# A change to a kernel

A Trainium2 kernel in raw Bass. Each change is traced through the code before it is run; then its result is given, and at the end why.

## The inputs

From the reference program:

~~~python
D_MODEL = 1024
BATCH = 1
SEQ = 512
DEPTH = 2
GRID_W = 64
MIX_WIDTH = 2 * D_MODEL
FOURIER_WIDTH = MIX_WIDTH // 2
N_FOURIER_GROUPS = 4
FOURIER_GROUP = FOURIER_WIDTH // N_FOURIER_GROUPS
ATTN_WIDTH = MIX_WIDTH - FOURIER_WIDTH
HEAD_DIM = 128
N_Q_HEADS = ATTN_WIDTH // HEAD_DIM
N_KV_HEADS = 2
Q_PER_KV = N_Q_HEADS // N_KV_HEADS
KV_WIDTH = N_KV_HEADS * HEAD_DIM
Q_BLOCK = 128
ROPE_THETA = 10000.0
ROPE_AXIS_DIM = HEAD_DIM // 2
RNN_WIDTH = MIX_WIDTH
N_RNN_BLOCKS = 16
RNN_BLOCK = RNN_WIDTH // N_RNN_BLOCKS
CONV_WIDTH = 4
CONV_LEFT = 2
RG_LRU_C = 8.0
NORM_EPS = 1e-6
EVEN_IN_WIDTH = 2 * FOURIER_WIDTH + ATTN_WIDTH + 2 * KV_WIDTH + ATTN_WIDTH
EVEN_SPLITS = (FOURIER_WIDTH,
               2 * FOURIER_WIDTH,
               2 * FOURIER_WIDTH + ATTN_WIDTH,
               2 * FOURIER_WIDTH + ATTN_WIDTH + KV_WIDTH,
               2 * FOURIER_WIDTH + ATTN_WIDTH + 2 * KV_WIDTH)
DEPTH_2 = 1
CHUNK = 64
EPS = 1e-6
GDN_HEADS = 8
GDN_DK = 128
def setup_inputs(seed=0):
    out = dict(first_inputs(seed))
    for name, value in second_inputs(seed + 1).items():
        if name != "x":
            out[name + "_2"] = value
    return out
def setup_inputs(seed=0):
    import zlib
    import numpy as np
    out = dict(_drawn_inputs(seed))
    spreads = {}
    factors = {'q_gain': 8.0,
     'k_gain': 4.675,
     'gate_a_b': 8.0,
     'gate_x_b': 5.785,
     'gdn_out_norm_w_2': 3.96,
     'hgrn_out_norm_w_2': 2.722,
     'norm_xattn_w_2': 5.196,
     'norm_mem_w_2': 5.15,
     'router_group_b_2': 64.0,
     'router_expert_b_2': 30.743,
     'final_norm_w_2': 7.628,
     'norm_ffn_w_2': 8.0}
    for name, (base, spread) in spreads.items():
        noise = np.random.default_rng([zlib.crc32(name.encode()), seed]).standard_normal(out[name].shape)
        drawn = base * np.exp(spread * noise) if base else spread * noise
        out[name] = jnp.asarray(drawn.astype(out[name].dtype))
    for name, factor in factors.items():
        out[name] = (out[name] * factor).astype(out[name].dtype)
    return out
~~~

## The kernel

This version passes the check below. Parts that the changes do not touch are left out, as marked.

~~~python
from contextlib import ExitStack
import numpy as np
import concourse.bass as bass
from concourse import mybir
F32 = mybir.dt.float32
F32R = mybir.dt.float32r
I32 = mybir.dt.int32
U32 = mybir.dt.uint32
ACT = mybir.ActivationFunctionType
ALU = mybir.AluOpType
AX = mybir.AxisListType
P = 128
SEQ = 512
NT = SEQ // P
D = 1024
KD = D // P
HD = 128
EPS = 1e-6
BIG = 1e30
GROUPS, GROUP = 4, 256
NQ, NKV = 8, 2
# ... lines 22 to 38 left out
def constants():
    out = {}
    c = np.arange(GROUP)
    ang = 2.0 * np.pi * ((c[:, None] * c[None, :]) % GROUP) / GROUP
# ... lines 43 to 51 stand in the diff
    col = (s % grid_w).astype(np.float32)[:, None] * inv[None, :]
    cos = np.concatenate([np.cos(row), np.cos(row), np.cos(col), np.cos(col)], 1)
    sin = np.concatenate([-np.sin(row), np.sin(row), -np.sin(col), np.sin(col)], 1)
    out["c_rope"] = np.stack([cos, sin]).astype(np.float32)
    i, j = np.arange(P)[:, None], np.arange(P)[None, :]
    same = lambda w: i // w == j // w
    masks = [
# ... lines 59 to 61 left out
        np.where(i <= j, 0.0, -BIG),
        np.where(i > j, 0.0, BIG),
# ... lines 64 to 69 left out
        np.ones((P, P)),
        np.broadcast_to(j, (P, P)),
# ... lines 72 to 76 left out
def build(nc, io):
    ctx = ExitStack()
    sems = {}
    REUSED = {
# ... lines 81 to 98 left out
        "xa_av": ("at_av", NQ),
        "xa_exp": ("at_exp", NQ * NT),
        "xa_pT": ("at_pT", NQ * NT),
        "xa_hi": ("at_hi", NQ),
# ... lines 103 to 129 stand in the diff
        "picked2": ("x_in1", 32),
        "picked3": ("x_in2", 32),
        "e_in4": ("x_in3", 48),
        "mem_in": ("gain_in", 32),
# ... lines 134 to 151 left out
    def after(name, n):
        return sem(name), (REUSED[name][1] + n if name in REUSED else n)
    def sem(name):
        if name in REUSED:
            name = REUSED[name][0]
        if name not in sems:
            sems[name] = ctx.enter_context(nc.semaphore(name))
        return sems[name]
# ... lines 160 to 174 left out
    def view(name, region, shape, dtype=F32, at=0):
        return nc.alloc_sbuf_tensor_at(name, shape, dtype, offset=regions + region * REG + at)
# ... lines 177 to 189 left out
    psum = [ctx.enter_context(nc.psum_tensor(f"bank{b}", [P, 512], F32)) for b in range(8)]
# ... lines 191 to 199 left out
    units, panels = [], []
# ... lines 201 to 209 left out
    def panel(srcs, evac, nj=4):
# ... lines 211 to 243 left out
    pn = {}
# ... lines 245 to 269 left out
    pn["xv"] = [panel(wcol(io["xattn_wkv_2"][0], D + c), "A", nj=MEM // P) for c in (0, 512)]
    pn["xq"] = [panel(wcol(io["xattn_wq_2"][0], c), "A") for c in (0, 512)]
    pn["xo"] = [panel(wcol(io["xattn_wo_2"][0], c), "D") for c in (0, 512)]
    resid = view("resid", 0, [P, NT, D])
    hT_hi, hT_lo = view("hT_hi", 1, [P, KD, SEQ], F32R), view("hT_lo", 2, [P, KD, SEQ], F32R)
    xs = view("xs", 3, [P, NT, D])
    prow = view("prow", 7, [P, 3, P], at=12288)
# ... lines 277 to 284 stand in the diff
    HC, HS = GROUP // 2, SEQ // 2
    ymixT = view("ymixT", 3, [P, KD, SEQ])
    fgate = view("fgate", 4, [P, KD, SEQ])
    mixf_hi, mixf_lo = view("mixf_hi", 5, [P, KD, SEQ], F32R), view("mixf_lo", 6, [P, KD, SEQ], F32R)
# ... lines 289 to 298 left out
    XC = 6
# ... lines 300 to 363 left out
    both = scratch("both", [P, NT, NE])
    before = scratch("before", [P, NT + 1, NE])
# ... lines 366 to 403 left out
    T0, T1, T2, T3 = 200, 232, 264, 296
    ABC, GG, BETA, NBETA, CUM, ECUM, EREST, SB, ELAST, PICK, DEC8 = 328, 392, 424, 456, 488, 520, 552, 584, 616, 648, 712
    qk_gain = small[:, ABC:ABC + 2 * HD].rearrange("p (k d) -> p k d", d=HD)
    def col(c, n=1):
        return small[:, c:c + n]
# ... lines 409 to 412 left out
    class Chain:
# ... lines 414 to 417 left out
            ins.then_inc(self.sem, 1)
        def wait(self):
            self.eng.wait_ge(self.sem, self.n)
        def link(self, ins):
# ... lines 422 to 431 stand in the diff
        slot = (len(units) + k) % RAW
        REUSED[f"e_in{k}"] = (f"raw_in{slot}", 16 * len(range(slot, len(units), RAW)))
    unit_free = {u["split"]: u["free"] for u in units}
    def tall_bank(p, j):
        return psum[4 + 2 * ((p - TALL) % 2) + j]
    def tall_end(p, j=1):
        return panels[p]["done"] + j + 1
    rows_at, feat_at = {}, {}
    r = f = 0
    for name, tiles, features in (("even", NT, KD), ("odd", NT, KD), ("final", NT, 0), ("mix", NT, KD), ("mem", MEM // P, KD),
# ... lines 442 to 460 left out
    def _(sp):
# ... lines 462 to 468 left out
        for u in units:
# ... lines 470 to 474 left out
            dst = raw[s][:]
            if u["src"].shape[1] == KD:
                dst = dst.rearrange("p k (h n) -> p (k h) n", h=2)
            sp.dma_start(dst, u["src"]).then_inc(sem(f"raw_in{s}"), 16)
# ... lines 479 to 525 left out
    def _(pool):
        def load(dst, src, name):
            pool.dma_start(dst, src).then_inc(sem(name), 16)
        def rows(r, k, src):
            n = src.shape[0]
            load(prow[r:r + n, k], src, "par_in")
# ... lines 532 to 542 left out
        rows(96, 1, io["gate_x_b"][0].rearrange("l r p -> (l r) p"))
        rows(0, 2, io["conv_w_2"][0].rearrange("l (r p) -> (l r) p", p=P))
        pool.wait_ge(sem("x_in3"), 16)
        pool.wait_ge(sem("raw_in1"), 16)
# ... lines 547 to 553 stand in the diff
        load(qk_gain[:, 0], io["q_gain"].to_broadcast([P, HD]), "gain_in")
        load(qk_gain[:, 1], io["k_gain"].to_broadcast([P, HD]), "gain_in")
        together(pool, 7)
        load(scan_mask[:], io["c_scan"], "late_in")
        load(out_norm[:, 0], io["gdn_out_norm_w_2"].to_broadcast([P, HD]), "late_in")
        load(out_norm[:, 1], io["hgrn_out_norm_w_2"].to_broadcast([P, HD]), "late_in")
        load(gdn_par[:, 0], io["gdn_a_log_2"].to_broadcast([P, HEADS]), "late_in")
        load(gdn_par[:, 1], io["gdn_dt_bias_2"].to_broadcast([P, HEADS]), "late_in")
        pool.wait_ge(sem("norm_rows"), at_row("odd", NT - 1))
        load(r_dram.rearrange("(t p) d -> p t d", p=P), resid[:], "resid_out")
        def gate_weights(blk):
            for g, w in enumerate(("gate_a_w", "gate_x_w")):
                load(gate_w[blk % 2][:, g], io[w][0][:, blk].rearrange("d c e -> c d e"), f"gates_in{blk % 2}")
# ... lines 567 to 590 left out
        def part(e, dst, level):
            return pool.tensor_tensor(dst, gs[e][2][:], m_level[level].unsqueeze(1).to_broadcast([P, 2, P]), ALU.mult)
        for n in range(0, 2 * HEADS, 4):
            for e in range(4):
                pool.wait_ge(sem("g_M"), 2 * (n + e) + 2)
                part(e, nm16[e][:, 1], 0).then_inc(sem("g_M16"), 1)
            for e in range(4):
                h, half = (n + e) // 2, e % 2
# ... lines 599 to 603 left out
                part(e, gs[e][0][:], 1).then_inc(sem("g_M32"), 1)
            for e in range(4):
                pool.wait_ge(*after("g_intra", n + e + 1))
                part(e, gs[e][1][:], 2).then_inc(sem("g_M64"), 1)
            for e in range(4):
                pool.wait_ge(sem("g_R4pe"), n + e + 1)
                part(e, nm16[e][:, 0], 3).then_inc(sem("g_M128"), 1)
# ... lines 611 to 615 left out
        pool.wait_ge(sem("panel_done"), last["done"] + last["nj"])
# ... lines 617 to 657 left out
    def _(pe):
        stage_n = [0]
        def stage(wait=True):
            stage_n[0] += 1
            if wait:
                together(pe, stage_n[0])
        def gemm(ps, act_in, feature, ntok=SEQ):
            for p in ps:
                pan = panels[p]
                if p >= 2:
                    old = panels[p - 2]
                    pe.wait_ge(sem("evac_act" if old["evac"] == "A" else "evac_dve"), old["at"] + old["nj"])
                for ui, m in enumerate(pan["units"]):
                    pe.wait_ge(sem("lo_done"), m + 1)
                    last_unit = ui == len(pan["units"]) - 1
                    wh, wl = w_hi[m % SPL], w_lo[m % SPL]
                    for j in range(pan["nj"]):
                        for k in range(4):
                            kk = 4 * ui + k
                            ah, al = act_in(kk)
                            first, last = kk == 0, last_unit and k == 3
                            if feature:
                                js = slice(j * P, j * P + P)
                                pairs = [(wh[:, k, js], ah), (wl[:, k, js], ah), (wh[:, k, js], al)]
                                out = psum[4 * (p % 2) + j][:, 0:ntok]
                            else:
                                js = slice(j * P, j * P + P)
                                pairs = [(ah[:, js], wh[:, k]), (ah[:, js], wl[:, k]), (al[:, js], wh[:, k])]
                                out = psum[4 * (p % 2) + j][:]
                            for x, (st, mv) in enumerate(pairs):
                                mm = pe.matmul(out, st, mv, start=first and x == 0, stop=last and x == 2)
                        if last_unit:
                            mm.then_inc(sem("panel_done"), 1)
                    if not last_unit:
                        mm.then_inc(sem("unit_used"), 1)
        def turn(name, t, fs):
            pe.wait_ge(sem("norm_rows"), at_row(name, t))
            for f in fs:
                tr = pe.transpose(norm_bank(name, f)[:, t * P:t * P + P], normed[name][:, t, f * P:f * P + P], ident)
                if t == NT - 1:
                    tr.then_inc(sem("norm_T"), 1)
        def norm(name, after_panels=None):
# ... lines 700 to 703 left out
            for half, p in enumerate(after_panels):
                pe.wait_ge(sem("evac_dve"), panels[p]["at"] + panels[p]["nj"])
                for t in range(NT - 1):
                    turn(name, t, range(4 * half, 4 * half + 4))
            turn(name, NT - 1, range(KD))
        def hT(k):
            return hT_hi[:, k], hT_lo[:, k]
        def hT_as_it_comes(name):
            there = set()
            def f(k):
# ... lines 714 to 716 left out
                return hT(k)
            return f
        stage()
        pe.wait_ge(sem("first_in"), 32)
        pe.transpose(psum[0][:, 0:KD], prow[0:KD, 0], ident[0:KD, 0:KD]).then_inc(sem("par_T"), 1)
        pe.wait_ge(sem("par_done"), 1)
# ... lines 723 to 755 stand in the diff
            g, h = i // 2, i % 2
            for k in range(2):
                mm = pe.matmul(psum[i][:], four_w[:, 2 * g + k, h * P:h * P + P], ymixT[:, 2 * g + k],
                               start=k == 0, stop=k == 1)
            mm.then_inc(sem("fw_done"), 1)
        stage(wait=False)
        pe.wait_ge(sem("fw_prod"), KD)
        gemm(pn["qkv"], hT, False)
        gemm(pn["a_gate"], hT, True)
        stage(wait=False)
        for t in range(NT):
            pe.wait_ge(sem("rope_done"), t + 1)
            for hg in range(3):
                i = 3 * t + hg
                if i in (0, 4):
                    done = panels[pn["a_gate"][i // 4]]
                    pe.wait_ge(sem("evac_act"), done["at"] + done["nj"])
                if i >= 8:
                    pe.wait_ge(sem("qkT_act"), i - 7)
                for h in range(4 * hg, min(4 * hg + 4, NQ + NKV)):
                    src = q_tok[:, t, h * HD:h * HD + HD] if h < NQ else kv_tok[:, t, (h - NQ) * HD:(h - NQ + 1) * HD]
# ... lines 777 to 815 left out
        stage(wait=False)
        norm("odd", pn["even_out"])
        stage(wait=False)
        def tall(p, act_in):
            old = panels[p - 2]
            pe.wait_ge(sem("evac_act" if old["evac"] == "A" else "evac_dve"), old["at"] + old["nj"])
# ... lines 822 to 832 left out
        def gates(blk):
            src = panels[pn["xr"][blk // 2]]
            pe.wait_ge(sem("evac_dve"), src["at"] + blk % 2 + 1)
# ... lines 836 to 848 left out
        stage(wait=False)
        def rnn_unit(o, u):
            if u == 0:
                if o == 0:
                    last = panels[pn["r_gate"][-1]]
                    pe.wait_ge(sem("evac_act"), last["at"] + last["nj"])
# ... lines 855 to 883 left out
        stage(wait=False)
# ... lines 885 to 897 left out
        def sums_of_decays():
            pe.wait_ge(*after("g_log", 1))
# ... lines 900 to 909 left out
        def bank(e, b):
            return psum[2 * e + b]
        def two(e, b, at, f, inc=None):
# ... lines 913 to 916 left out
        def two_T(e, b, at, f, inc=None):
# ... lines 918 to 959 left out
        stage(wait=False)
        last = panels[pn["qkv2"][-2]]
        pe.wait_ge(sem("evac_dve"), last["at"] + last["nj"])
# ... lines 963 to 965 left out
        pe.wait_ge(sem("evac_dve"), last["at"] + last["nj"])
# ... lines 967 to 1013 left out
        for t in range(NT):
            s_in = gstate[t % 2]
            ts = slice(t * P, t * P + P)
            if t:
                for h in range(HEADS):
# ... lines 1019 to 1022 left out
                    if h % 4 == 3:
                        mm.then_inc(sem("s_ws"), 1)
            for h in range(HEADS):
                if h % 4 == 0:
                    pe.wait_ge(*after("s_v", 2 * t + h // 4 + 1))
                    if t:
                        pe.wait_ge(*after("s_o", 2 * (t - 1) + h // 4 + 1))
# ... lines 1030 to 1041 left out
        def branch(b, w_panels):
# ... lines 1043 to 1045 left out
            for half in range(2):
                last = panels[(pn["og_" + b] + gate)[1 + half]]
                pe.wait_ge(sem("evac_act"), last["at"] + last["nj"])
# ... lines 1049 to 1063 left out
        stage(wait=False)
# ... lines 1065 to 1068 left out
        pe.wait_ge(sem("evac_act"), last["at"] + last["nj"])
# ... lines 1070 to 1108 left out
        stage(wait=False)
# ... lines 1110 to 1114 left out
        stage(wait=False)
        last = panels[pn["mix_out"][0]]
        pe.wait_ge(sem("evac_dve"), last["at"] + last["nj"])
# ... lines 1118 to 1129 left out
        pe.wait_ge(sem("evac_act"), last["at"] + last["nj"])
        norm("x")
        gemm(pn["xq"], hT_as_it_comes("x"), True)
        stage(wait=False)
        last = panels[pn["xq"][-1]]
        pe.wait_ge(sem("evac_act"), last["at"] + last["nj"])
# ... lines 1136 to 1169 left out
        stage(wait=False)
# ... lines 1171 to 1177 left out
        for half, p in enumerate(pn["xo"]):
            pe.wait_ge(sem("evac_dve"), panels[p]["at"] + panels[p]["nj"])
# ... lines 1180 to 1269 left out
    def _(act):
        stage_n = [0]
        next_hi = [0]
        def stage(wait=True):
            stage_n[0] += 1
            act.activation(mark_a[0:1, 0:1], mark_a[0:1, 1:2], ACT.Copy).then_inc(sem("act_stage"), 1)
            if wait:
                together(act, stage_n[0])
# ... lines 1278 to 1286 left out
        def gemm(ps, evac, ahead=SPL):
            for x, p in enumerate(ps):
                m0 = panels[p]["units"][0]
                hi_to(m0 + 2)
                if x and evac:
                    read(ps[x - 1], x - 1, evac)
                hi_to(m0 + len(panels[p]["units"]))
            if ahead:
                hi_to(next_hi[0] + 1)
            if evac:
                read(ps[-1], len(ps) - 1, evac)
            hi_to(panels[ps[-1]]["units"][-1] + 1 + ahead)
        def read(p, x, evac):
            for j in range(panels[p]["nj"]):
                act.wait_ge(sem("panel_done"), panels[p]["done"] + j + 1)
                ins = evac(x, j, psum[4 * (p % 2) + j])
                if panels[p]["evac"] == "A":
                    ins.then_inc(sem("evac_act"), 1)
        def to(dst, func=ACT.Copy, **kw):
# ... lines 1306 to 1312 left out
        def norm_rows(name, src, tiles=range(NT), added=None):
            for t in tiles:
                if added:
                    act.wait_ge(sem("evac_dve"), panels[added]["at"] + t + 1)
                square(name, src, t)
                root(name, t)
        def norm_T(name, g, hi, nt=NT):
            for f in range(KD):
                act.wait_ge(sem("norm_T"), feat_at[name] + (f | 1 if name == "mem" else f) + 1)
                bank = norm_bank(name, f)
                act.activation(hi[:, f], bank, ACT.Copy, scale=pcol(g + f)).then_inc(sem("norm_hi"), 1)
# ... lines 1324 to 1326 left out
        act.activation(pcol(G_EVEN, KD), psum[0][:, 0:KD], ACT.Copy).then_inc(sem("par_done"), 1)
        for t in range(NT):
            act.wait_ge(sem(f"x_in{t}"), 16)
            norm_rows("even", resid, (t,))
            if t == 1:
# ... lines 1332 to 1353 stand in the diff
            act.activation(mixf_hi[:, i], fgate[:, i], ACT.Copy).then_inc(sem("fw_hi"), 1)
        stage()
        def qkv_out(x, j, bank):
            for h in range(4 if x < 2 else NKV):
                n = j * (NQ + NKV) + 4 * x + h
                act.activation(squares[n // 32][:, n % 32], bank[:, h * HD:h * HD + HD], ACT.Square, accum_out=col(ST + n))
            return act.activation(q_tok[:, j, x * 512:x * 512 + 512] if x < 2 else kv_tok[:, j], bank[:], ACT.Copy)
# ... lines 1361 to 1364 left out
        stage(wait=False)
# ... lines 1366 to 1399 left out
        stage(wait=False)
        norm_rows("odd", resid, added=pn["even_out"][-1])
        norm_T("odd", G_ODD, hT_hi)
        stage(wait=False)
# ... lines 1404 to 1411 left out
        def gate_silu(i):
            for j in range(2):
                act.wait_ge(sem("panel_done"), tall_end(pn["r_gate"][i], j))
                act.activation(rgate[:, 2 * i + j], tall_bank(pn["r_gate"][i], j)[:], ACT.Silu).then_inc(sem("evac_act"), 1)
# ... lines 1416 to 1426 left out
        def tanhs(b):
            if b < 2:
                act.wait_ge(sem("resid_out"), 16)
            for it, c in its_of(b):
                act.wait_ge(sem("gate_sig"), 2 * it + 1)
                act.activation(rt[:, it % 8], rr[:, it % 8], ACT.Tanh, scale=col(HALF + c)).then_inc(sem("rg_tanh"), 1)
        def exps(b):
            for it, c in its_of(b):
                act.wait_ge(sem("rg_tanh"), it + 1)
                act.activation(rr[:, it % 8], rr[:, it % 8], ACT.Exp, scale=col(DECAY + c)).then_inc(sem("rg_a"), 1)
# ... lines 1437 to 1473 left out
        stage(wait=False)
# ... lines 1475 to 1498 left out
        stage(wait=False)
# ... lines 1500 to 1506 left out
        def conv2_base(n):
            p = pn["qkv2"][n]
            for j in range(2):
                f = 2 * n + j
                act.wait_ge(sem("panel_done"), tall_end(p, j))
                act.activation(qkvT[:, f], tall_bank(p, j)[:], ACT.Copy, scale=pcol(CONV2 + 72 + f)).then_inc(sem("conv2_base"), 1)
        def silu2(n):
            done = panels[pn["qkv2"][n]]
            act.wait_ge(sem("evac_dve"), done["at"] + done["nj"])
# ... lines 1516 to 1530 left out
        def gbank(e, b, at=0, n=256):
            return psum[2 * e + b][:, at:at + n].rearrange("p (x c j) -> p x c j", c=2, j=P) if n == 512 \
                else psum[2 * e + b][:, at:at + n].rearrange("p (c j) -> p c j", j=P)
        def decay_rows(n, es):
            for e in es:
                if n:
                    act.wait_ge(sem("g_M32"), n + e - 3)
                act.activation(gs[e][0][:], u_tok[:, 2 * (e % 2):2 * (e % 2) + 2, (n + e) // 2], ACT.Exp).then_inc(sem("g_EB"), 1)
        def decays(n, es, slot, name):
            for e in es:
                act.wait_ge(*after(name, n + e + 1))
                for c in range(2):
                    k = (2 * (e % 2) + c) * HEADS + (n + e) // 2
                    ins = act.activation(gs[e][slot][:, c], gs[e][slot][:, c], ACT.Exp, bias=col((GG if slot == 1 else CUM) + k),
                                         scale=1.0 if slot == 1 else -1.0)
# ... lines 1546 to 1548 left out
        for n in range(3 * HEADS // 2):
# ... lines 1550 to 1566 left out
            if n == 3:
                act.wait_ge(sem("ab_done"), 2)
                act.activation(col(ABC, 64), psum[1][:, 0:64], ACT.Copy).then_inc(sem("ab_act"), 1)
                act.wait_ge(*after("late_in", 80))
                act.wait_ge(sem("ab_act"), 2)
                act.activation(col(BETA, 32).rearrange("p (t h) -> p t h", h=HEADS), ab[:, :, HEADS:], ACT.Sigmoid).then_inc(sem("g_act"), 1)
                act.activation(col(T3, 8), gdn_par[:, 0], ACT.Exp).then_inc(sem("g_act"), 1)
                act.wait_ge(*after("g_abs", 1))
                act.activation(col(T1, 32), col(T1, 32), ACT.Exp, scale=-1.0).then_inc(sem("g_act"), 1)
            if n == 5:
                act.wait_ge(*after("g_cum", 2))
                act.activation(cum_rows[:], psum[2][0:32, 128:256], ACT.Copy).then_inc(sem("cum_out"), 1)
                act.activation(col(ECUM, 32), psum[2][:, 0:32], ACT.Exp).then_inc(sem("g_ecum"), 1)
                act.activation(col(EREST, 32), psum[3][:, 0:32], ACT.Exp).then_inc(sem("g_ecum"), 1)
# ... lines 1581 to 1588 left out
            if n == 10:
                act.wait_ge(*after("cum_back", 16))
                act.activation(col(ELAST, 32).rearrange("p (t h) -> p t h", h=HEADS), u_tok[:, :, :, P - 1], ACT.Exp).then_inc(sem("g_ecum"), 1)
# ... lines 1592 to 1594 left out
        stage(wait=False)
# ... lines 1596 to 1598 left out
        for n in range(0, 2 * HEADS, 4):
# ... lines 1600 to 1622 left out
            for e in EE:
                act.wait_ge(sem("g_uwpe"), n + e + 1)
                h, half = (n + e) // 2, e % 2
                act.activation(u_tok[:, 2 * half:2 * half + 2, h], gbank(e, 1), ACT.Copy).then_inc(sem("g_uw"), 1)
                act.activation(qkvT[:, HEADS + h, 256 * half:256 * half + 256], psum[2 * e + 1][:, 256:512], ACT.Copy).then_inc(sem("g_uw"), 1)
# ... lines 1628 to 1630 left out
        for t in range(NT):
            for hg in range(2):
                act.wait_ge(*after("s_ope", 2 * t + hg + 1))
                act.activation(u_tok[:, t, 4 * hg:4 * hg + 4], psum[2 + hg][:].rearrange("p (h d) -> p h d", d=P),
                               ACT.Copy).then_inc(sem("s_o"), 1)
        def branch(b, w_panels):
# ... lines 1637 to 1639 left out
            dst = merged if b == "a" else gate_b
# ... lines 1641 to 1658 left out
        def exps(hs):
            for h in hs:
                act.wait_ge(*after("h_q", h + 1))
                act.activation(hexp[:, h], hcum[:, h], ACT.Exp, scale=-1.0).then_inc(sem("h_en"), 1)
            for h in hs:
                act.wait_ge(*after("h_d", h + 1))
                act.activation(hcum[:, h], hcum[:, h], ACT.Exp).then_inc(sem("h_ed"), 1)
# ... lines 1666 to 1670 left out
        for h in H8:
            act.wait_ge(*after("h_cum", h + 1))
            act.activation(hexp[:, h], hcum[:, h], ACT.Exp).then_inc(sem("h_e"), 1)
            act.activation(col(DEC8 + 8 * h, 8), hcum[:, h, QC - 1::QC], ACT.Exp).then_inc(sem("h_dec"), 1)
# ... lines 1675 to 1694 left out
        stage(wait=False)
# ... lines 1696 to 1698 left out
        act.wait_ge(sem("evac_dve"), last["at"] + last["nj"])
# ... lines 1700 to 1738 left out
        stage(wait=False)
# ... lines 1740 to 1745 left out
        act.activation(logits[:, :, 0:NG], logits[:, :, 0:NG], ACT.Exp).then_inc(sem("rt_act"), 1)
        act.wait_ge(*after("rt_exp", 2))
        act.activation(weight[:, 1], weight[:, 1], ACT.Exp).then_inc(sem("rt_act"), 1)
# ... lines 1749 to 1825 left out
    def _(dve):
        own = Chain(dve, "dve_own")
        stage_n = [0]
        next_lo = [0]
        def stage(wait=True):
            stage_n[0] += 1
            dve.memset(mark_d[0:1, 0:1], 0.0).then_inc(sem("dve_stage"), 1)
            if wait:
                together(dve, stage_n[0])
        def lo_to(m_end):
            while next_lo[0] < min(m_end, len(split_of)):
                m = next_lo[0]
                dve.wait_ge(sem("hi_done"), m + 1)
                dve.tensor_tensor(w_lo[m % SPL][:], raw[split_of[m] % RAW][:], f32(w_hi[m % SPL][:]),
                                  ALU.subtract).then_inc(sem("lo_done"), 1)
                next_lo[0] += 1
        def gemm(ps, evac, ahead=SPL, before_last=None, read_last=True):
            for x, p in enumerate(ps):
                m0 = panels[p]["units"][0]
                lo_to(m0 + 2)
                if x and evac:
                    read(ps[x - 1], x - 1, evac)
                lo_to(m0 + len(panels[p]["units"]))
            if ahead:
                lo_to(next_lo[0] + 1)
            if before_last:
                before_last()
            if evac and read_last:
                read(ps[-1], len(ps) - 1, evac)
            lo_to(panels[ps[-1]]["units"][-1] + 1 + ahead)
# ... lines 1856 to 1858 left out
        def read_one(p, x, j, evac):
            dve.wait_ge(sem("panel_done"), panels[p]["done"] + j + 1)
# ... lines 1861 to 1869 left out
        def scale(name, src, t, rows=None, gain=None):
# ... lines 1871 to 1878 left out
        def norm_rows(name, src, tiles=range(NT), add=None, **kw):
            for x, t in enumerate(tiles):
                if add:
                    add(t)
                if x:
                    scale(name, src, tiles[x - 1], **kw)
                variance(name, t)
            scale(name, src, tiles[-1], **kw)
        def norm_T(name, g, hi, lo, nt=NT):
            for f in range(KD):
                dve.wait_ge(sem("norm_hi"), feat_at[name] + (f | 1 if name == "mem" else f) + 1)
                bank = norm_bank(name, f)
                dve.scalar_tensor_tensor(lo[:, f], bank, pcol(g + f), f32(hi[:, f]), ALU.mult, ALU.subtract).then_inc(sem("norm_lo"), 1)
# ... lines 1892 to 1899 left out
            own.link(dve.scalar_tensor_tensor(out, out, 1.0, e, ALU.add, ALU.mult))
            own.link(dve.tensor_scalar(tmp, z, 0.0, None, ALU.max))
            own.link(dve.scalar_tensor_tensor(out, out, 2.0, tmp, ALU.mult, ALU.add))
        own(dve.memset(mark_d[:], 0.0))
# ... lines 1904 to 1910 stand in the diff
        lo_to(1)
# ... lines 1912 to 1923 stand in the diff
        dve.wait_ge(sem("lam_exp"), 1)
        own.link(dve.tensor_scalar(col(T0, 32), pcol(LAM, 32), -1.0, None, ALU.mult))
        softplus(col(T0, 32), col(T1, 32), col(DECAY, 32), col(HALF, 32), 32)
        own.link(dve.tensor_scalar(col(HALF, 32), col(DECAY, 32), 4.0, None, ALU.mult))
        own.link(dve.tensor_scalar(col(DECAY, 32), col(DECAY, 32), -8.0, None, ALU.mult))
# ... lines 1929 to 1943 stand in the diff
            dve.tensor_tensor(fgate[:, i], psum[i][:], fgate[:, i], ALU.mult).then_inc(sem("fw_prod"), 1)
        for i in range(KD):
            dve.wait_ge(sem("fw_hi"), i + 1)
            dve.tensor_tensor(mixf_lo[:, i], fgate[:, i], f32(mixf_hi[:, i]), ALU.subtract)
# ... lines 1948 to 1950 left out
        dve.wait_ge(sem("evac_act"), last["at"] + last["nj"])
# ... lines 1952 to 1957 left out
        for t in range(NT):
            if t in (1, 2):
                lo_to(next_lo[0] + 1)
# ... lines 1961 to 1979 left out
        def row_max(i):
            dve.wait_ge(sem("at_sc"), i + 1)
            own.link(dve.tensor_reduce(col(T0 + i % 32), psum[i % 4][:], AX.X, ALU.max))
            dve.tensor_scalar(col(T0 + i % 32), col(T0 + i % 32), -HD ** -0.5, None, ALU.mult).then_inc(sem("at_max"), 1)
# ... lines 1984 to 2006 left out
        stage(wait=False)
# ... lines 2008 to 2011 left out
        stage(wait=False)
        def conv(i):
            for j in range(2):
                f = 2 * i + j
                bank, x = tall_bank(pn["xr"][i], j), xc[:, f % XC]
# ... lines 2017 to 2022 left out
                tap(3, slice(0, SEQ - 1), slice(1, SEQ)).then_inc(sem("evac_dve"), 1)
# ... lines 2024 to 2027 left out
        def recurrence(blk):
            dve.wait_ge(sem("rg_sqrt"), blk // 2 + 1)
            for it in (2 * blk, 2 * blk + 1):
# ... lines 2031 to 2035 left out
                back = slice(None, None, -1) if it % 2 else slice(None)
# ... lines 2037 to 2039 left out
            src = panels[pn["r_gate"][blk // 2]]
            dve.wait_ge(sem("evac_act"), src["at"] + blk % 2 + 1)
            dve.tensor_tensor(rgate[:, blk], rgate[:, blk], h, ALU.mult).then_inc(sem("rg_prod"), 1)
        def rnn_lo(k):
            dve.wait_ge(sem("rp_hi"), k + 1)
            dve.tensor_tensor(rp_lo[:, 4 * k:4 * k + 4], rgate[:, 4 * k:4 * k + 4], f32(rp_hi[:, 4 * k:4 * k + 4]),
                              ALU.subtract).then_inc(sem("rp_lo"), 1)
# ... lines 2047 to 2066 left out
        stage(wait=False)
# ... lines 2068 to 2091 left out
        stage(wait=False)
        dve.wait_ge(*after("final_in", 16))
        add = added(pn["odd_out"])
# ... lines 2095 to 2106 left out
        def conv2(n):
            p = pn["qkv2"][n]
            for j in range(2):
                f, bank = 2 * n + j, tall_bank(p, j)
# ... lines 2111 to 2120 left out
        def decays():
            dve.wait_ge(*after("late_in", 80))
# ... lines 2123 to 2125 left out
            dve.scalar_tensor_tensor(col(T1, 32), col(T0, 32), -1.0, col(T0, 32), ALU.mult, ALU.max).then_inc(sem("g_abs"), 1)
# ... lines 2127 to 2131 left out
            dve.tensor_copy(col(T0, 1), col(GG, 1)).then_inc(sem("g_log"), 1)
# ... lines 2133 to 2146 left out
        def gbank(e, b, at=0):
# ... lines 2148 to 2174 left out
        for n in range(3 * HEADS // 2):
# ... lines 2176 to 2184 left out
            if n == 1:
                dve.wait_ge(sem("ab_hi"), 1)
                dve.tensor_tensor(wab_lo[:], w_ab[:], f32(wab_hi[:]), ALU.subtract).then_inc(sem("ab_lo"), 1)
            if n == 3:
                decays()
            if n == 5:
# ... lines 2191 to 2195 left out
                dve.tensor_copy(col(T0, 1), col(CUM, 1)).then_inc(sem("g_ready"), 1)
# ... lines 2197 to 2206 left out
        stage(wait=False)
# ... lines 2208 to 2248 left out
        for t in range(NT):
            s_in, s_out = gstate[t % 2], gstate[(t + 1) % 2]
            for hg in range(2):
                hs = slice(4 * hg, 4 * hg + 4)
                if t:
                    dve.wait_ge(*after("s_ws", 2 * (t - 1) + hg + 1))
                    dve.wait_ge(*after("s_ds", 2 * (t - 1) + hg + 1))
                    dve.tensor_tensor(vnew[:, hs], u_tok[:, t, hs], psum[hg][:].rearrange("p (h d) -> p h d", d=P),
                                      ALU.subtract).then_inc(sem("s_v"), 1)
                else:
                    dve.tensor_copy(vnew[:, hs], u_tok[:, t, hs]).then_inc(sem("s_v"), 1)
# ... lines 2260 to 2272 left out
        def branch(b, w_panels):
# ... lines 2274 to 2290 left out
            dve.wait_ge(sem("evac_act"), last["at"] + last["nj"])
# ... lines 2292 to 2295 left out
            for f in range(KD):
# ... lines 2297 to 2299 left out
                dve.tensor_tensor(y_lo[:, f], psum[4 * (gate[1 - f // 4] % 2) + f % 4][:], f32(y_hi[:, f]), ALU.subtract).then_inc(sem("y_lo"), 1)
# ... lines 2301 to 2303 left out
            else:
# ... lines 2305 to 2308 left out
                def merged_lo(k):
                    dve.wait_ge(*after("mg_hi", k + 1))
                    dve.tensor_tensor(mg_lo[:, 4 * k:4 * k + 4], merged[:, 4 * k:4 * k + 4], f32(mg_hi[:, 4 * k:4 * k + 4]),
                                      ALU.subtract).then_inc(sem("mg_lo"), 1)
# ... lines 2313 to 2319 left out
        def scale_keys(hs):
# ... lines 2321 to 2323 left out
            for h in hs:
# ... lines 2325 to 2330 left out
                dve.tensor_tensor(cum, col(T0 + 8 * h, 8).unsqueeze(2).to_broadcast([P, SEQ // QC, QC]), cum, ALU.subtract).then_inc(sem("h_d"), 1)
# ... lines 2332 to 2336 left out
        dve.wait_ge(sem("evac_act"), last["at"] + last["nj"])
# ... lines 2338 to 2346 left out
        dve.wait_ge(sem("evac_act"), last["at"] + last["nj"])
# ... lines 2348 to 2378 left out
        stage(wait=False)
# ... lines 2380 to 2388 left out
        def xrow_max(i):
            dve.wait_ge(*after("xa_sc", i + 1))
            own.link(dve.tensor_reduce(col(T0 + i), psum[i % 4][:, 0:MEM], AX.X, ALU.max))
            dve.tensor_scalar(col(T0 + i), col(T0 + i), -XD ** -0.5, None, ALU.mult).then_inc(sem("xa_max"), 1)
        def xhead_lo(h):
            for c in range(2):
                dve.wait_ge(*after("xa_hi", 2 * h + c + 1))
                dve.tensor_tensor(xo_lo[:, 2 * h + c], psum[6 + c][:], f32(xo_hi[:, 2 * h + c]),
                                  ALU.subtract).then_inc(sem("xa_lo"), 1)
# ... lines 2398 to 2410 left out
        def gu_lo(b, us):
            for u in us:
                dve.wait_ge(sem("gu_hi"), 4 * b + u + 1)
                dve.tensor_tensor(e_lo[u][:], eraw[u][:], f32(e_hi[u][:]), ALU.subtract).then_inc(sem("gu_lo"), 1)
        stage(wait=False)
# ... lines 2416 to 2451 left out
        dve.tensor_tensor(logits[:, :, 0:NG], logits[:, :, 0:NG], bc(g_max, NG), ALU.subtract).then_inc(sem("rt_exp"), 1)
# ... lines 2453 to 2455 left out
        dve.tensor_tensor(weight[:, 1], v2, v1, ALU.subtract).then_inc(sem("rt_exp"), 1)
# ... lines 2457 to 2464 left out
        pos, _, first, further, r = per_t[0:5]
        eid = per_t[8]
        extra, total, start, _ = per_e
# ... lines 2468 to 2513 left out
        def d_lo(b, us):
            for u in us:
                dve.wait_ge(sem("d_hi"), 2 * b + u + 1)
                dve.tensor_tensor(e_lo[4 + u][:], eraw[4 + u][:], f32(e_hi[4 + u][:]), ALU.subtract).then_inc(sem("d_lo"), 1)
# ... lines 2518 to 2523 left out
        def x_lo(b):
            dve.wait_ge(sem("x_hi"), b + 1)
            dve.tensor_tensor(bT[:, :, 1], psum[2][:].rearrange("p (k r) -> p k r", r=BLK), f32(bT[:, :, 0]),
                              ALU.subtract).then_inc(sem("x_lo"), 1)
# ... lines 2528 to 2580 left out
    io = {name: nc.dram_tensor(name, a.shape, mybir.dt.from_np(a.dtype), kind="ExternalInput").ap()
          for name, a in arrays.items()}
# ... lines 2583 to 2586 left out
~~~

## The check

Each version is built for the chip and then run in the instruction-level simulator with its race detector on. The run must end, and the outputs must be finite and agree with the reference within bounds. A version can fail by a data race, a semaphore race, a deadlock, NaN or inf, wrong values, a read of memory that it has not written, or a refusal by the build. The simulator fills memory that was never written with NaN and refuses most reads of bytes that still belong to an earlier tile.

## Change 1, to the kernel above

~~~diff
--- before.py
+++ after.py
@@ -43,9 +43,15 @@
     half = GROUP // 2
     out["c_dft_c"] = (np.concatenate([np.cos(ang)[:, :half + 1], np.sin(ang)[:, 1:half]], 1) / np.sqrt(GROUP)).astype(np.float32)
     s = np.arange(SEQ)
-    ang = 2.0 * np.pi * ((s[:, None] * s[None, :]) % SEQ) / SEQ
     half = SEQ // 2
-    out["c_dft_s"] = (np.concatenate([np.cos(ang)[:, :half + 1], -np.sin(ang)[:, 1:half]], 1) / np.sqrt(SEQ)).astype(np.float32)
+    quarter = half // 2
+    def turn(k, s):
+        return 2.0 * np.pi * ((s[:, None] * k[None, :]) % SEQ) / SEQ
+    even, odd = np.arange(0, half + 1, 2), np.arange(1, half, 2)
+    low, up = np.arange(quarter), np.arange(1, quarter + 1)
+    out["c_dft_s"] = (np.concatenate([np.cos(turn(even, low)), np.cos(turn(odd, low)), -np.sin(turn(odd, up)),
+                                      -np.sin(turn(even[1:-1], up))], 1) / np.sqrt(SEQ)).astype(np.float32)
+    out["c_dft_q"] = (np.cos(turn(even, up[-1:])) / np.sqrt(SEQ)).astype(np.float32)
     grid_w, axis = 64, HD // 2
     inv = (np.float32(10000.0) ** (-np.arange(0, axis, 2, dtype=np.float32) / np.float32(axis))).astype(np.float32)
     row = (s // grid_w).astype(np.float32)[:, None] * inv[None, :]
@@ -103,27 +109,28 @@
         "xa_max": ("at_max", NQ * NT),
         "xa_norm": ("at_norm", NQ * NT),
         "xa_lo": ("at_prod", NQ),
-        "s_v": ("z_dve", 2 * KD),
+        "s_v": ("z_dve", 6),
         "s_new": ("fw_prod", KD),
         "mg_lo": ("rope_done", NT),
         "l2_mul": ("rg_floor", 2 * RB // BATCH),
-        "g_abs": ("lam_abs", 1),
-        "g_log": ("lb_diff", 1),
+        "lb_diff": ("lam_abs", 1),
+        "g_abs": ("lam_abs", 2),
+        "g_log": ("lam_abs", 3),
         "l2_var": ("qk_var", 1),
-        "s_o": ("z_act", 2 * KD),
+        "s_o": ("z_act", 18),
         "mg_hi": ("fw_hi", KD),
         "l2_sq": ("ix", 2 * RB),
         "l2_std": ("qk_std", 1),
         "g_act": ("lam_exp", 1),
         "g_ecum": ("lb_sig", 1),
-        "s_ws": ("z_done", GROUPS * NT // 2),
+        "s_ws": ("z_done", GROUPS),
         "s_ope": ("y_done", KD),
         "s_ds": ("fw_done", KD),
         "l2_ss": ("par_T", 4),
         "g_cum": ("gate_done", 4 * RB),
         "router_in": ("h_saved", 16),
         "last_in": ("h_back", 16),
-        "late_in": ("dft_in", 80),
+        "late_in": ("dft_in", 96),
         "out_saved": ("x_in0", 64),
         "final_in": ("rope_in", 16),
         "picked0": ("x_in0", 48),
@@ -277,8 +284,11 @@
     normed = {"even": xs, "odd": view("xs_odd", 4, [P, NT, D]), "final": view("xs_final", 7, [P, NT, D]), "x": xs, "ffn": xs, "last": xs}
     normed["mix"] = normed["final"]
     finT = view("finT", 3, [P, KD, SEQ])
-    zz = view("zz", 4, [P, NT, GROUPS, 2, 2, P])
-    dft_s = view("dft_s", 6, [P, NT, SEQ])
+    z_re, z_im = view("z_re", 4, [P, GROUPS, 2, 2, P]), view("z_im", 4, [P, GROUPS, 2, 2, P], at=8192)
+    z_q = view("z_q", 5, [1, GROUPS, 2, P])
+    folds = [view(f"folds{b}", 5, [P, 2, SEQ], at=4096 + 4096 * b) for b in range(2)]
+    dft_s = view("dft_s", 6, [P, SEQ])
+    dft_q = view("dft_q", 6, [1, SEQ // 4 + 1], at=4096)
     four_w = view("four_w", 7, [P, KD, GROUP])
     y_odd = view("y_odd", 6, [P, KD, SEQ // 2 - 1], at=8192)
     dft_c = view("dft_c", 7, [P, 2, GROUP], at=8192)
@@ -422,10 +432,11 @@
             self(ins)
             self.wait()
     def z_parts(i):
-        g, t = i // (NT // 2), 2 * (i % (NT // 2))
-        bank, z = psum[i][:].rearrange("p (t c) -> p t c", c=GROUP), zz[:, t:t + 2, g]
-        return ((z[:, :, 0, 0], bank[:, :, 0:HC]), (z[:, :, 0, 1, 1:], bank[:, :, HC + 1:]),
-                (z[:, :, 1, 0], bank[:, :, HC:0:-1]), (z[:, :, 1, 1, 1:], bank[:, :, GROUP - 1:HC:-1]))
+        g = i
+        re, im = psum[g][:, 0:2 * (HC + 1)].rearrange("p (x c) -> p x c", c=HC + 1), psum[g][:, 2 * (HC + 1):].rearrange("p (x c) -> p x c", c=HC - 1)
+        return ((z_re[:, g, 0], re[:, :, 0:HC]), (z_re[:, g, 1], re[:, :, HC:0:-1]),
+                (z_im[:, g, 0, :, 1:], im), (z_im[:, g, 1, :, 1:], im[:, :, ::-1]),
+                (z_q[:, g, 0], psum[4 + g][0:1, 0:HC]), (z_q[:, g, 1], psum[4 + g][0:1, HC:0:-1]))
     def qkT_bank(i):
         return psum[(4 * (pn["a_gate"][0] % 2) + i) % 8]
     for k in range(RAW):
@@ -547,7 +558,8 @@
         load(masks[:, 1:], io["c_masks"][1:].rearrange("k p n -> p k n"), "dft_in")
         load(tokid[:], io["c_tok"], "dft_in")
         load(dft_c[:], io["c_dft_c"].rearrange("(k p) n -> p k n", p=P), "dft_in")
-        load(dft_s[:], io["c_dft_s"].rearrange("(t p) n -> p t n", p=P), "dft_in")
+        load(dft_s[:], io["c_dft_s"], "dft_in")
+        load(dft_q[:], io["c_dft_q"], "dft_in")
         load(four_w[:], io["fourier_w"][0].rearrange("g (k p) e -> p (g k) e", p=P), "dft_in")
         load(rope[:], io["c_rope"].rearrange("r (t p) n -> p r t n", p=P), "rope_in")
         together(pool, 1)
@@ -723,33 +735,54 @@
         norm("even")
         gemm(pn["f_in"], hT_as_it_comes("even"), True)
         stage(wait=False)
-        pe.wait_ge(sem("dft_in"), 16 * 5)
-        for i in range(GROUPS * NT // 2):
-            g = i // (NT // 2)
-            if i % 4 == 0:
-                done = panels[pn["f_in"][i // 4]]
+        pe.wait_ge(sem("dft_in"), 16 * 6)
+        RE, IM = slice(0, HC + 1), slice(HC + 1, GROUP)
+        def channels(g):
+            if g == 0:
+                done = panels[pn["f_in"][0]]
                 pe.wait_ge(sem("evac_act"), done["at"] + done["nj"])
-            for tt in range(2):
-                t = 2 * (i % (NT // 2)) + tt
+            pe.wait_ge(sem("folded"), g + 1)
+            at = 0
+            for x, part in enumerate((RE, RE, IM, IM)):
+                n = part.stop - part.start
                 for k in range(2):
-                    mm = pe.matmul(psum[i][:, tt * GROUP:tt * GROUP + GROUP], finT[:, 2 * g + k, t * P:t * P + P], dft_c[:, k],
-                                   start=k == 0, stop=k == 1)
+                    pe.matmul(psum[g][:, at:at + n], finT[:, 2 * g + k, x * P:x * P + P], dft_c[:, k, part], start=k == 0, stop=k == 1)
+                at += n
+        def quarter(g):
+            if g:
+                pe.wait_ge(sem("par_done"), g + 1)
+            for k in range(2):
+                mm = pe.matmul(psum[4 + g][0:1, RE], finT[:, 2 * g + k, SEQ - 1:SEQ], dft_c[:, k, RE], start=k == 0, stop=k == 1)
             mm.then_inc(sem("z_done"), 1)
-        pe.wait_ge(sem("z_act"), 2 * KD)
-        pe.wait_ge(sem("z_dve"), 2 * KD)
+        channels(0)
+        done = panels[pn["f_in"][1]]
+        pe.wait_ge(sem("evac_act"), done["at"] + done["nj"])
         pe.wait_ge(sem("par_in"), 16 * 11)
         for k, n in enumerate((104, 128, 96)):
             pe.transpose(psum[5 + k][:, 0:n], prow[0:n, k], ident[0:n, 0:n]).then_inc(sem("par_T"), 1)
+        quarter(0)
+        for g in range(1, GROUPS):
+            channels(g)
+            quarter(g)
         for i in range(KD):
             g, h = i // 2, i % 2
-            if i >= 5:
-                pe.wait_ge(sem("par_done"), i - 3)
-            for r, c in ((0, slice(0, HS + 1)), (1, slice(HS + 1, SEQ))):
-                for t in range(NT):
-                    mm = pe.matmul(psum[i][:, c], zz[:, t, g, h, r], dft_s[:, t, c], start=t == 0, stop=t == NT - 1)
-            mm.then_inc(sem("y_done"), 1)
-        stage()
-        gemm(pn["f_gate"], hT, True)
+            n = min(i, GROUPS - 1)
+            pe.wait_ge(sem("z_act"), (6, 12, 12, 18)[n])
+            if n >= 2:
+                pe.wait_ge(sem("z_dve"), 6)
+            c = [0, HC + 1, GROUP + 1, GROUP + 1 + HC, SEQ]
+            pe.matmul(psum[i][:, 0:HS + 1:2], z_re[:, g, h, 0], dft_s[:, c[0]:c[1]], start=True, stop=False)
+            pe.matmul(psum[i][:, 0:HS + 1:2], z_q[:, g, h], dft_q[:], start=False, stop=True)
+            pe.matmul(psum[i][:, 1:HS:2], z_re[:, g, h, 1], dft_s[:, c[1]:c[2]], start=True, stop=True)
+            pe.matmul(psum[i][:, HS + 1:SEQ:2], z_im[:, g, h, 0], dft_s[:, c[2]:c[3]], start=True, stop=True)
+            pe.matmul(psum[i][:, HS + 2:SEQ:2], z_im[0:P - 1, g, h, 1], dft_s[0:P - 1, c[3]:c[4]], start=True, stop=True).then_inc(sem("y_done"), 1)
+        stage(wait=False)
+        pe.wait_ge(sem("y_mix"), 4)
+        pe.wait_ge(sem("y_odd"), 4)
+        gemm(pn["f_gate"][0:1], hT, True)
+        pe.wait_ge(sem("y_mix"), KD)
+        pe.wait_ge(sem("y_odd"), KD)
+        gemm(pn["f_gate"][1:2], hT, True)
         old = panels[pn["f_gate"][-1]]
         pe.wait_ge(sem("evac_act"), old["at"] + old["nj"])
         for i in range(KD):
@@ -1332,22 +1365,22 @@
                 hi_to(1)
         norm_T("even", G_EVEN, hT_hi)
         gemm(pn["f_in"], to(lambda x, j: finT[:, 4 * x + j]))
-        stage()
-        for i in range(0, GROUPS * NT // 2, 2):
-            act.wait_ge(sem("z_done"), i + 1)
-            for dst, src in z_parts(i):
-                act.activation(dst, src, ACT.Copy).then_inc(sem("z_act"), 1)
+        stage(wait=False)
         for k, (r, n, c) in enumerate(((KD, 104 - KD, KD), (0, 128, PAR1), (0, 96, PAR2))):
             act.wait_ge(sem("par_T"), k + 2)
             act.activation(pcol(c, n), psum[5 + k][:, r:r + n], ACT.Copy).then_inc(sem("par_done"), 1)
-        act.wait_ge(sem("lam_abs"), 1)
-        act.activation(col(T1, 32), col(T0, 32), ACT.Exp, scale=-1.0).then_inc(sem("lam_exp"), 1)
-        act.wait_ge(sem("lb_diff"), 1)
-        act.activation(col(T3, 8), col(T2, 8), ACT.Sigmoid).then_inc(sem("lb_sig"), 1)
+        for g in (0, 1, 3):
+            act.wait_ge(sem("z_done"), g + 1)
+            for dst, src in z_parts(g):
+                act.activation(dst, src, ACT.Copy).then_inc(sem("z_act"), 1)
         for i in range(KD):
             act.wait_ge(sem("y_done"), i + 1)
             act.activation(y_odd[:, i], psum[i][:, HS + 1:SEQ], ACT.Copy).then_inc(sem("y_odd"), 1)
-        stage()
+        stage(wait=False)
+        act.wait_ge(sem("lam_abs"), 1)
+        act.activation(col(T1, 32), col(T0, 32), ACT.Exp, scale=-1.0).then_inc(sem("lam_exp"), 1)
+        act.wait_ge(*after("lb_diff", 1))
+        act.activation(col(T3, 8), col(T2, 8), ACT.Sigmoid).then_inc(sem("lb_sig"), 1)
         gemm(pn["f_gate"], to(lambda x, j: fgate[:, 4 * x + j], ACT.Silu))
         for i in range(KD):
             act.wait_ge(sem("fw_prod"), i + 1)
@@ -1904,7 +1937,7 @@
         own(dve.memset(mark_a[:], 0.0))
         own.link(dve.memset(small[:], 0.0))
         own(dve.memset(col(PICK + HEADS - 1), 1.0))
-        own(dve.memset(zz[:, :, :, :, 1, 0:1], 0.0))
+        own(dve.memset(z_im[:, :, :, :, 0:1], 0.0))
         own.wait()
         stage()
         norm_rows("even", resid, (0, 1))
@@ -1912,12 +1945,41 @@
         norm_rows("even", resid, (2, 3))
         dve.wait_ge(sem("par_done"), 1)
         norm_T("even", G_EVEN, hT_hi, hT_lo)
-        gemm(pn["f_in"], None)
-        stage()
-        for i in range(1, GROUPS * NT // 2, 2):
-            dve.wait_ge(sem("z_done"), i + 1)
-            for dst, src in z_parts(i):
-                dve.tensor_copy(dst, src).then_inc(sem("z_dve"), 1)
+        def fold_pair(g):
+            x, t = finT[:, 2 * g:2 * g + 2], folds[g % 2]
+            done = panels[pn["f_in"][g // 2]]
+            dve.wait_ge(sem("evac_act"), done["at"] + 2 * (g % 2) + 2)
+            own(dve.tensor_tensor(t[:, :, 1:HS], x[:, :, 1:HS], x[:, :, SEQ - 1:HS:-1], ALU.add))
+            own(dve.tensor_tensor(t[:, :, HS + 1:SEQ], x[:, :, 1:HS], x[:, :, SEQ - 1:HS:-1], ALU.subtract))
+            own(dve.tensor_copy(t[:, :, 0:HS + 1:HS], x[:, :, 0:SEQ:HS]))
+            own.wait()
+            Q = HS // 2
+            own(dve.tensor_tensor(x[:, :, 0:Q], t[:, :, 0:Q], t[:, :, HS:Q:-1], ALU.add))
+            own(dve.tensor_tensor(x[:, :, Q:HS], t[:, :, 0:Q], t[:, :, HS:Q:-1], ALU.subtract))
+            own(dve.tensor_tensor(x[:, :, HS:HS + Q - 1], t[:, :, HS + 1:HS + Q], t[:, :, SEQ - 1:HS + Q:-1], ALU.add))
+            own(dve.tensor_tensor(x[:, :, HS + Q:SEQ - 1], t[:, :, HS + 1:HS + Q], t[:, :, SEQ - 1:HS + Q:-1], ALU.subtract))
+            own.wait()
+            dve.tensor_copy(x[:, :, HS + Q - 1:SEQ:Q], t[:, :, HS + Q:0:-HS]).then_inc(sem("folded"), 1)
+        def first_folds():
+            fold_pair(0)
+            fold_pair(1)
+        gemm(pn["f_in"], None, ahead=1, before_last=first_folds)
+        stage(wait=False)
+        fold_pair(2)
+        fold_pair(3)
+        dve.wait_ge(sem("z_done"), 3)
+        for dst, src in z_parts(2):
+            dve.tensor_copy(dst, src).then_inc(sem("z_dve"), 1)
+        lo_to(next_lo[0] + 1)
+        for i in range(KD):
+            dve.wait_ge(sem("y_odd"), i + 1)
+            even, odd = psum[i][:, 1:HS], y_odd[:, i]
+            s, back = slice(1, HS), slice(SEQ - 1, HS, -1)
+            plus, minus = (s, back) if i % 2 == 0 else (back, s)
+            dve.tensor_tensor(ymixT[:, i, plus], even, odd, ALU.add)
+            dve.tensor_tensor(ymixT[:, i, minus], even, odd, ALU.subtract)
+            dve.tensor_copy(ymixT[:, i, 0:SEQ:HS], psum[i][:, 0:HS + 1:HS]).then_inc(sem("y_mix"), 1)
+        stage(wait=False)
         dve.wait_ge(sem("par_done"), 4)
         dve.scalar_tensor_tensor(col(T0, 32), pcol(LAM, 32), -1.0, pcol(LAM, 32), ALU.mult, ALU.max).then_inc(sem("lam_abs"), 1)
         dve.tensor_tensor(col(T2, 8), pcol(LB, 8), pcol(LB + 8, 8), ALU.subtract).then_inc(sem("lb_diff"), 1)
@@ -1929,15 +1991,6 @@
         dve.wait_ge(sem("lb_sig"), 1)
         own.link(dve.tensor_copy(col(LBC, 8), col(T3, 8)))
         own.link(dve.tensor_scalar(col(OML, 8), col(T3, 8), -1.0, 1.0, ALU.mult, ALU.add))
-        for i in range(KD):
-            dve.wait_ge(sem("y_odd"), i + 1)
-            even, odd = psum[i][:, 1:HS], y_odd[:, i]
-            s, back = slice(1, HS), slice(SEQ - 1, HS, -1)
-            plus, minus = (s, back) if i % 2 == 0 else (back, s)
-            dve.tensor_tensor(ymixT[:, i, plus], even, odd, ALU.add)
-            dve.tensor_tensor(ymixT[:, i, minus], even, odd, ALU.subtract)
-            dve.tensor_copy(ymixT[:, i, 0:SEQ:HS], psum[i][:, 0:HS + 1:HS])
-        stage()
         gemm(pn["f_gate"], None)
         for i in range(KD):
             dve.wait_ge(sem("fw_done"), i + 1)
~~~

### Trace

1. Inventory, in diff order.
   - Constants: `c_dft_s` becomes [128,512], and `c_dft_q` is a new [1,129].
   - REUSED: new bases for `s_v`, `s_o`, `s_ws`, `late_in`. `lb_diff`, `g_abs` and `g_log` all move onto `lam_abs`.
   - Views: `z_re`, `z_im` (region 4), `z_q`, `folds` (region 5), `dft_s`, `dft_q` (region 6). `z_parts` now has six copies.
   - Pool: one extra DMA on `dft_in`.
   - PE: `channels`, `quarter`, a five-matmul second transform, and waits on `y_mix`/`y_odd` instead of a stage.
   - ACT: parameter copies go first, then z copies for 0, 1, 3; the lambda work moves later and the stages no longer wait.
   - DVE: `fold_pair`, z copies for 2, the `ymixT` loop moved earlier and given `y_mix`.

2. Space, with a [P,KD,SEQ] region being 16384 bytes.
   - `z_re` is 4·2·2·128·4 = 8192 bytes and `z_im` at 8192 is the same, so region 4 is exactly filled.
   - `z_q` is 4096 bytes. `folds` are 4096 each at 4096 and 8192, ending at 12288.
   - Old `zz` was 32768 bytes, covering regions 4 and 5, so region 5 was already claimed for this phase.
   - `dft_s` is 2048 bytes, `dft_q` is 516 at 4096, and `y_odd` begins at 8192. None overlap.

3. First fold, with HS=256.
   - `t[1:256]` is x[s]+x[512-s]: 255 elements against 511..257, also 255.
   - `t[257:512]` is the difference, and the copy fills t[0] and t[256] from x[0] and x[256]. All 512 positions are written.

4. Second fold, with Q=128.
   - x[0:128] and x[128:256] take t[0..127] ± t[256..129], 128 each.
   - x[256:383] and x[384:511] take t[257..383] ± t[511..385], 127 each.
   - The last copy writes `HS + Q - 1:SEQ:Q` = 383, 511 from `HS + Q:0:-HS` = 384, 128. So x[383]=d[128] and x[511]=t[128], the quarter point. Every position of x is refilled exactly once.

5. Does the algebra match? Cosine at 256-s keeps its sign for even k and flips for odd, so the sum goes with even and the difference with odd. At s=128 odd cosine is zero, hence only the even part needs `z_q`. Sine is the opposite: the sum goes with odd k and includes s=128, while the even part has rows 1..127. Columns of `c_dft_s` are 129+128+128+127 = 512, and PE's `c` is [0,129,257,385,512]. Rows `low` are 0..127 and rows `up` are 1..128, as stored. The last block uses `z_im[0:P - 1...]`, which excludes row 127, the quarter point's misplaced sine. It agrees.

6. Layout of bank g: parts RE, RE, IM, IM take 129+129+127+127 = 512 columns. `z_parts` cuts 0:258 by 129 and 258:512 by 127. `z_re[:, g, 0]` is [P,2,128] with x second, and PE reads `z_re[:, g, h, 0]` for even and `[..., 1]` for odd. For h=1 the channels run 128..1 and the sine 127..1. The sign is handled by the swapped `plus, minus` for odd i. Column 0 of `z_im` is read by PE and comes from the early memset, followed by DVE's `stage()` and PE's first `stage()`.

7. Do outputs land correctly? Targets are 0:257:2 (129), 1:256:2 (128), 257:512:2 (128), 258:512:2 (127). Sine k goes to 256+k, so `y_odd` from 257 has k=1..255, matching `psum[i][:, 1:HS]`.

8. Accumulation bits. The pair `start=True, stop=False` then `z_q` `start=False` is adjacent, on identical columns. The next start clears bits, not data, by the Trainium skill's PSUM page, and no later matmul adds to those columns. In `channels` each two-step group ends before the next begins. K=1, K=127 and M=1 all start at partition 0. Operands are SBUF and outputs PSUM.

9. Bank reuse.
   - `channels(0)` waits for all four of f_in[0]'s evacuations, freeing banks 0-3. Banks 4-7 wait for f_in[1].
   - Transposes occupy 5, 6, 7. `quarter(1)` waits par_done 2, `quarter(2)` 3, `quarter(3)` 4; ACT's copies produce 2, 3, 4 in that order.
   - y at i=0 needs z_act 6. i=1 overwrites bank 1, waits 12. i=2 overwrites bank 2, waits `z_dve` 6. i=3 waits 18.
   - i=4..7 reuse the quarter banks, already read by then. Data of g=i//2 is covered as well.

10. Could f_gate overwrite unread y? Its first panel waits `y_mix` 4 and `y_odd` 4, its second waits KD for both. By stream order the panels are 2 and 3, so banks 0-3 and then 4-7. DVE waits `y_odd` i+1 before reading bank i, so ACT and DVE never read a bank together.

11. Memory overlap: `ymixT` shares region 3 with `finT`. DVE's first `ymixT` write follows y_odd 1, hence y_done 1, hence every `channels` and `quarter` matmul, since matmuls complete in program order. `fgate` over `z_re`/`z_im` is written after `panel_done` of f_gate, again behind all y matmuls. `mixf_hi` over `z_q`/`folds` follows `fw_prod`.

12. Ordering inside `fold_pair`. It waits evac_act at+2 or at+4, the two chunks it reads. `own.wait()` separates reading x from overwriting it, and a second one precedes the copy carrying `folded`, so `folded` implies the four writes. `folds[0]` is rewritten at g=2 after g=0's readers on the same strict FIFO, with g=1's waited chain between.

13. Is there a cycle? DVE with `ahead=1` prepares lo for units 0..4, then folds 0 and 1 on evacuations ACT makes earlier. ACT's f_in gemm runs ahead by SPL before its parameter copies. It could stall only if a raw slot needed a lo that DVE holds back until z_done 3, that is if RAW < SPL-1. SPL and RAW are left out; `e_in4` having its own alias beside the `e_in{k}` loop suggests RAW=4, so SPL up to 5 is safe. Afterwards DVE waits z_done 3, needing folded 3 (already given) and par_done 3 from ACT, which waits only on PE. ACT's later wait for `lam_abs` follows all eight `y_odd`. PE's f_gate[0] has lo for units 4 and 5 from `lo_to(next_lo[0] + 1)`.

14. Semaphore totals: z_dve 6, z_act 3·6=18, z_done 4, y_done 8, par_T 4, par_done 4. Six `dft_in` DMAs give 96, matching `16 * 6` and `late_in`. `lam_abs` counts 1, lb_diff 2, g_abs 3, g_log 4, all from DVE in program order, and waiters go through `after`. Net new semaphores: `folded` and `y_mix`, less `lb_diff`. The full total is not visible.

15. Stages: each of ACT and DVE still makes two calls in this stretch, so later numbers such as `together(pool, 7)` keep their meaning. `four_w`/`ymixT` readers are covered by dft_in 96 and y_mix KD. Lambda columns are read after par_done 4.

16. Forecast: no printed line leads to a fault. The riskiest access is f_gate's matmuls into the banks of y without a barrier, closed by `pe.wait_ge(sem("y_mix"), 4)` and the later wait for KD. Left as residual risk are the unseen SPL/RAW, the semaphore total, and the builder's handling of the -HS step. A pass is expected.

Verdict before the run: it passes the check (chance of passing: 86 in 100).

### Result

The version passed the check. It also gave the right result on a Trainium2 chip.

## Why change 1 passed

A near version failed with a data race:

~~~text
PsumBankConflict: PSUM bank conflict (core 0): DVE READ(bank0) and the earlier Activation READ(bank0) both use PSUM bank 0, partitions 0-31, and nothing orders them: the earlier instruction is Activation instruction #38 and engine DVE is only synchronized with Activation instructions through #31.
Prior Instruction I-10549 : ACT Activation out=[dt.float32@z_re_72_set+256:[[2048, 128], [1, 256]]] in=[dt.float32@bank0_set+128:[[512, 128], [129, 2], [-1, 128]], 0, 1, 0] func=ActivationFunctionType.Copy  update:S[z_act]++1
[cut]
~~~

From that version to this one (the hunks that bear on the fault; 2 others are left out):

~~~diff
--- before.py
+++ after.py
@@ -435,7 +435,7 @@
         g = i
         re, im = psum[g][:, 0:2 * (HC + 1)].rearrange("p (x c) -> p x c", c=HC + 1), psum[g][:, 2 * (HC + 1):].rearrange("p (x c) -> p x c", c=HC - 1)
-        return (((z_re[:, g, 0], re[:, :, 0:HC]), (z_re[:, g, 1], re[:, :, HC:0:-1])),
-                ((z_im[:, g, 0, :, 1:], im), (z_im[:, g, 1, :, 1:], im[:, :, ::-1])),
-                ((z_q[:, g, 0], psum[4 + g][0:1, 0:HC]), (z_q[:, g, 1], psum[4 + g][0:1, HC:0:-1])))
+        return ((z_re[:, g, 0], re[:, :, 0:HC]), (z_re[:, g, 1], re[:, :, HC:0:-1]),
+                (z_im[:, g, 0, :, 1:], im), (z_im[:, g, 1, :, 1:], im[:, :, ::-1]),
+                (z_q[:, g, 0], psum[4 + g][0:1, 0:HC]), (z_q[:, g, 1], psum[4 + g][0:1, HC:0:-1]))
     def qkT_bank(i):
         return psum[(4 * (pn["a_gate"][0] % 2) + i) % 8]
@@ -768,6 +768,7 @@
             g, h = i // 2, i % 2
             n = min(i, GROUPS - 1)
-            pe.wait_ge(sem("z_act"), 4 * n + 4)
-            pe.wait_ge(sem("z_dve"), 2 * n + 2)
+            pe.wait_ge(sem("z_act"), (6, 12, 12, 18)[n])
+            if n >= 2:
+                pe.wait_ge(sem("z_dve"), 6)
             c = [0, HC + 1, GROUP + 1, GROUP + 1 + HC, SEQ]
             pe.matmul(psum[i][:, 0:HS + 1:2], z_re[:, g, h, 0], dft_s[:, c[0]:c[1]], start=True, stop=False)
@@ -1369,8 +1370,7 @@
             act.wait_ge(sem("par_T"), k + 2)
             act.activation(pcol(c, n), psum[5 + k][:, r:r + n], ACT.Copy).then_inc(sem("par_done"), 1)
-        for g in range(GROUPS):
+        for g in (0, 1, 3):
             act.wait_ge(sem("z_done"), g + 1)
-            real, _, quarter = z_parts(g)
-            for dst, src in real + quarter:
+            for dst, src in z_parts(g):
                 act.activation(dst, src, ACT.Copy).then_inc(sem("z_act"), 1)
         for i in range(KD):
@@ -1968,10 +1968,8 @@
         fold_pair(2)
         fold_pair(3)
-        for g in range(GROUPS):
-            dve.wait_ge(sem("z_done"), g + 1)
-            for dst, src in z_parts(g)[1]:
-                dve.tensor_copy(dst, src).then_inc(sem("z_dve"), 1)
-            if g == 0:
-                lo_to(next_lo[0] + 1)
+        dve.wait_ge(sem("z_done"), 3)
+        for dst, src in z_parts(2):
+            dve.tensor_copy(dst, src).then_inc(sem("z_dve"), 1)
+        lo_to(next_lo[0] + 1)
         for i in range(KD):
             dve.wait_ge(sem("y_odd"), i + 1)
~~~

The Trainium skill's PSUM page decides it: two different engines may not access one bank in the same 32-partition quadrant at once, reads against reads included. The easiest place to break this is the copy out of the first transform. In the near version ACT took `real + quarter` and DVE took `z_parts(g)[1]` for every g, both released by the same `z_done` value. Nothing ordered the two engines on bank g.

The message names a DVE read and an earlier ACT read of bank0. The ACT one writes `z_re` from `bank0_set+128`, the reversed real part. The DVE instruction is not printed; it is likely the `z_im` copy.

Here one engine owns each pair of banks: ACT runs `for g in (0, 1, 3)` and DVE only `z_parts(2)`, so banks 2 and 6 are DVE's and the others ACT's. ACT's parameter copy from bank 6 comes earlier: `quarter(2)` waits `par_done` 3 before the `z_done` 3 that releases DVE. PE's `(6, 12, 12, 18)[n]` and `z_dve` 6 hold each overwrite behind its owner's six copies. In the later y reads, DVE waits `y_odd` i+1, so ACT's read of that bank has finished.

The trace in hindsight. The forecast was right. Steps 9 and 10 come closest: step 9 recounts 6, 12, 6 and 18 before each overwrite, and step 10 closes the ACT and DVE reads of y. The trace never asked whether ACT and DVE could read one bank during the z copies, which is how the near version failed; step 1 only lists the split. One detail of step 1 is false: `g_abs` does not move onto `lam_abs`; it was already there, and only its base changes from 1 to 2. Nothing later rests on it, and step 14 counts the order correctly. Step 13 rested on a guess at left-out `RAW` and `SPL` ("suggests RAW=4"), and step 14 left the semaphore total open. The passing run settles that this build has no deadlock there, fits its semaphores and accepts the -HS step.

To carry over. When copies out of a PSUM bank are shared between ACT and DVE, check that each bank and quadrant has one reading engine or a wait between the two; reads at different columns of one bank still collide.
